# A change to a kernel

A Trainium2 kernel in Tile for eight cores. Each change is traced through the code before it is run; then its result is given, and at the end why.

## The reference

~~~python
import math, functools
import jax, jax.numpy as jnp
from jax import lax
import numpy as np
D_MODEL = 4096
BATCH = 1
SEQ = 256
DEPTH = 1
CHUNK = 64
LEFT_CHUNKS = 8
BAND = LEFT_CHUNKS + 1
ATT_WIDTH = D_MODEL // 2
CONV_WIDTH = D_MODEL - ATT_WIDTH
N_HEADS = 16
HEAD_DIM = ATT_WIDTH // N_HEADS
MAX_REL = 256
CONV_K = 31
PLE_DIM = 256
EPS = 1e-6
NEG_INF = -1e30
IN_COLS = 4 * ATT_WIDTH + 3 * CONV_WIDTH
kernel_name = "hymba_chunked_attn_conformer_conv_block"
def rms_norm(x, g):
    xf = x.astype(jnp.float32)
    y = xf * lax.rsqrt(jnp.mean(xf * xf, axis=-1, keepdims=True) + EPS)
    return (y * g.astype(jnp.float32)).astype(x.dtype)
def layer_norm(x, g, b):
    xf = x.astype(jnp.float32)
    mu = jnp.mean(xf, axis=-1, keepdims=True)
    xc = xf - mu
    var = jnp.mean(xc * xc, axis=-1, keepdims=True)
    y = xc * lax.rsqrt(var + EPS) * g.astype(jnp.float32) + b.astype(jnp.float32)
    return y.astype(x.dtype)
def rel_bias(table):
    i = np.arange(CHUNK)[:, None, None]
    j = np.arange(BAND)[None, :, None]
    k = np.arange(CHUNK)[None, None, :]
    dist = (LEFT_CHUNKS - j) * CHUNK + i - k
    idx = np.clip(dist, -MAX_REL, MAX_REL) + MAX_REL
    return table[:, idx].astype(jnp.float32)
def chunked_attention(q, k, v, table):
    B, T, H, Dh = q.shape
    NC = T // CHUNK
    qc = (q * (Dh ** -0.5)).reshape(B, NC, CHUNK, H, Dh)
    pad = ((0, 0), (LEFT_CHUNKS * CHUNK, 0), (0, 0), (0, 0))
    kc = jnp.pad(k, pad).reshape(B, NC + LEFT_CHUNKS, CHUNK, H, Dh)
    vc = jnp.pad(v, pad).reshape(B, NC + LEFT_CHUNKS, CHUNK, H, Dh)
    s = jnp.stack(
        [jnp.einsum('bcqhd,bckhd->bhcqk', qc, kc[:, j:j + NC],
                    preferred_element_type=jnp.float32) for j in range(BAND)],
        axis=4)
    s = s + rel_bias(table)[None, :, None]
    valid = (np.arange(NC)[:, None] - LEFT_CHUNKS + np.arange(BAND)[None, :]) >= 0
    s = jnp.where(valid[None, None, :, None, :, None], s, NEG_INF)
    pr = jax.nn.softmax(s.reshape(B, H, NC, CHUNK, BAND * CHUNK), axis=-1)
    pr = pr.reshape(B, H, NC, CHUNK, BAND, CHUNK).astype(v.dtype)
    o = functools.reduce(
        lambda acc, t: acc + t,
        [jnp.einsum('bhcqk,bckhd->bcqhd', pr[:, :, :, :, j], vc[:, j:j + NC]) for j in range(BAND)])
    return o.reshape(B, T, H * Dh)
def conv_module(a, g, w_dw, b_dw, ln_g, ln_b, w_pw, b_pw):
    u = a * jax.nn.sigmoid(g)
    u = jnp.pad(u, ((0, 0), (CONV_K - 1, 0), (0, 0)))
    u = lax.conv_general_dilated(
        u, w_dw[:, None, :], window_strides=(1,), padding='VALID',
        dimension_numbers=('NWC', 'WIO', 'NWC'),
        feature_group_count=CONV_WIDTH) + b_dw
    u = jax.nn.silu(layer_norm(u, ln_g, ln_b))
    return u @ w_pw + b_pw
def setup_float32(seed: int = 0) -> dict:
    key = jax.random.key(0)
    ks = jax.random.split(key, 20)
    n = jax.random.normal
    f = jnp.float32
    return {
        "x": n(ks[0], (BATCH, SEQ, D_MODEL), f),
        "p": n(ks[1], (DEPTH, BATCH, SEQ, PLE_DIM), f),
        "norm_in_g": 1.0 + 0.05 * n(ks[2], (DEPTH, D_MODEL), f),
        "w_in": n(ks[3], (DEPTH, D_MODEL, IN_COLS), f) * D_MODEL ** -0.5,
        "rel_table": 0.1 * n(ks[4], (DEPTH, N_HEADS, 2 * MAX_REL + 1), f),
        "w_dw": n(ks[5], (DEPTH, CONV_K, CONV_WIDTH), f) * CONV_K ** -0.5,
        "b_dw": 0.02 * n(ks[6], (DEPTH, CONV_WIDTH), f),
        "conv_ln_g": 1.0 + 0.05 * n(ks[7], (DEPTH, CONV_WIDTH), f),
        "conv_ln_b": 0.02 * n(ks[8], (DEPTH, CONV_WIDTH), f),
        "w_pw": n(ks[9], (DEPTH, CONV_WIDTH, CONV_WIDTH), f) * CONV_WIDTH ** -0.5,
        "b_pw": 0.02 * n(ks[10], (DEPTH, CONV_WIDTH), f),
        "attn_out_g": 1.0 + 0.05 * n(ks[11], (DEPTH, ATT_WIDTH), f),
        "conv_out_g": 1.0 + 0.05 * n(ks[12], (DEPTH, CONV_WIDTH), f),
        "w_out": n(ks[13], (DEPTH, D_MODEL, D_MODEL), f) * D_MODEL ** -0.5,
        "ple_norm_g": 1.0 + 0.05 * n(ks[14], (DEPTH, D_MODEL), f),
        "w_ple_gate": n(ks[15], (DEPTH, D_MODEL, D_MODEL), f) * D_MODEL ** -0.5,
        "b_ple_gate": 0.02 * n(ks[16], (DEPTH, D_MODEL), f),
        "w_ple": n(ks[17], (DEPTH, PLE_DIM, D_MODEL), f) * PLE_DIM ** -0.5,
        "final_g": 1.0 + 0.05 * n(ks[18], (D_MODEL,), f),
    }
def reference_float32(x, p, norm_in_g, w_in, rel_table, w_dw, b_dw, conv_ln_g, conv_ln_b,
              w_pw, b_pw, attn_out_g, conv_out_g, w_out, ple_norm_g, w_ple_gate,
              b_ple_gate, w_ple, final_g):
    B, T, _ = x.shape
    h = x
    for i in range(DEPTH):
        xn = rms_norm(h, norm_in_g[i])
        proj = xn @ w_in[i]
        q, k, v, z_a, a_c, g_c, z_c = jnp.split(
            proj, np.cumsum([ATT_WIDTH] * 4 + [CONV_WIDTH] * 2)[:6].tolist(), axis=-1)
        shp = (B, T, N_HEADS, HEAD_DIM)
        y_a = chunked_attention(q.reshape(shp), k.reshape(shp), v.reshape(shp), rel_table[i])
        y_a = rms_norm(y_a, attn_out_g[i]) * jax.nn.silu(z_a)
        y_c = conv_module(a_c, g_c, w_dw[i], b_dw[i], conv_ln_g[i], conv_ln_b[i], w_pw[i], b_pw[i])
        y_c = rms_norm(y_c, conv_out_g[i]) * jax.nn.silu(z_c)
        h = h + jnp.concatenate([y_a, y_c], axis=-1) @ w_out[i]
        gate = jax.nn.sigmoid(rms_norm(h, ple_norm_g[i]) @ w_ple_gate[i] + b_ple_gate[i])
        h = h + gate * (p[i] @ w_ple[i])
    return rms_norm(h, final_g)
_drawn_inputs = setup_float32
def setup_float32(seed=0):
    import zlib
    import numpy as np
    out = dict(_drawn_inputs(seed))
    spreads = {}
    factors = {'b_dw': 3.814,
     'conv_ln_g': 2.827,
     'conv_ln_b': 8.0,
     'b_pw': 5.087,
     'attn_out_g': 3.434,
     'conv_out_g': 3.451,
     'ple_norm_g': 27.21,
     'b_ple_gate': 64.0}
    for name, (base, spread) in spreads.items():
        noise = np.random.default_rng([zlib.crc32(name.encode()), seed]).standard_normal(out[name].shape)
        drawn = base * np.exp(spread * noise) if base else spread * noise
        out[name] = __import__('jax').numpy.asarray(drawn.astype(out[name].dtype))
    for name, factor in factors.items():
        out[name] = (out[name] * factor).astype(out[name].dtype)
    return out
def setup_inputs():
    return {k: jnp.asarray(v).astype(jnp.bfloat16) for k, v in setup_float32(0).items()}
def reference(**inputs):
    out = reference_float32(**{k: v.astype(jnp.float32) for k, v in inputs.items()})
    return jax.tree.map(lambda v: v.astype(jnp.bfloat16), out)
~~~

## The kernel

This version passes the check below. Parts that the changes do not touch are left out, as marked.

~~~python
import concourse.bass as bass
import concourse.tile as tile
from concourse import mybir
from concourse.kernels.custom_comms.operand import DstId, remote_transfer
from concourse.libnrt import PhysicalAddress, get_dma_mask_from_physical, logical_to_physical_core_id
from concourse.masks import make_identity
BF = mybir.dt.bfloat16
F32 = mybir.dt.float32
AF = mybir.ActivationFunctionType
ALU = mybir.AluOpType
AX = mybir.AxisListType
ENG = mybir.EngineType
CORES = ("core_a", "core_b", "hbm")
EPS = 1e-6
NEG = -1e30
def input_shard_spec():
    return {
        "rel_table": (None, CORES, None),
        "w_dw": (None, None, CORES),
        "b_dw": (None, CORES),
        "conv_ln_g": (None, CORES),
        "conv_ln_b": (None, CORES),
# ... lines 23 to 33 left out
def kernel(tc: tile.TileContext, ins: dict, outs: list) -> None:
    nc = tc.nc
    out = outs[0]
    with (
        tc.sbuf_pool(name="const", bufs=1) as cp,
        tc.sbuf_pool(name="wgt", bufs=1) as wp,
        tc.sbuf_pool(name="work", bufs=1) as sb,
        tc.psum_pool(name="ps", bufs=1) as pp,
    ):
        _body(tc, nc, ins, out, cp, wp, sb, pp)
def _body(tc, nc, ins, out, cp, wp, sb, pp):
    x = ins["x"][0]
    w_in = ins["w_in"][0]
    def ct(shape, dt, name):
        return cp.tile(shape, dt, name=name, tag=name)
    def wt(shape, dt, name, tag=None, bufs=1):
        return sb.tile(shape, dt, name=name, tag=tag or name, bufs=bufs)
    def acc(name):
        return pp.tile([128, 512], F32, name=name, tag="acc", bufs=5)
    def trp(shape, dt, name):
        return pp.tile(shape, dt, name=name, tag="tr", bufs=3)
    def wchunk(shape, name):
        return wp.tile(shape, BF, name=name, tag="w", bufs=19)
# ... lines 57 to 59 left out
    ya_full = ct([128, 8, 520], BF, "ya_all")
    ya_all = ya_full[:, :, 0:516]
    yc_full = ct([128, 8, 520], BF, "yc_all")
    yc_all = yc_full[:, :, 0:516]
# ... lines 64 to 66 left out
    h_all = [s_full, h1_all]
    o_all = [ya_full[:], yc_full[:]]
    with (
        tc.manual_schedule(engines={ENG.PE, ENG.SP, ENG.DVE, ENG.Activation, ENG.Pool}),
        tc.collective(
            replica_groups=[list(range(8))],
            shared_outs=[t[:] for t in (xr, st_all, s_full, ya_full, yc_full, h1_all)],
            sems=10,
        ) as cc,
    ):
        def exchange(i, dst, src):
            inc = cc.remote_dma_broadcast_einops(
                dst[:].bitcast(mybir.dt.uint16) if dst.dtype == BF else dst[:], src[:].bitcast(mybir.dt.uint16) if src.dtype == BF else src[:], remote_sem=cc.sems[i], repeat="R p f -> S p R f"
            )
            cc.wait_inc(cc.sems[i], inc, acquire=[dst[:]])
        vec0 = ct([20, 128], BF, "vec0")
        warm = ct([128, 512], BF, "warm")
        nc.vector.memset(warm[:], 0.0)
        wps = acc("warm_ps")
        def warm_up(n):
            for _ in range(n):
                nc.tensor.matmul(wps[:], lhsT=warm[:, 0:128], rhs=warm[:], start=True, stop=True)
# ... lines 89 to 92 left out
        def load_x(ci):
            xc = wt([128, 2, 512], BF, f"xs{ci}", "xs", 5)
            cols = slice(ci * 512, ci * 512 + 512) if ci < 2 else bass.ds(own0 + (ci - 2) * 512, 512)
            (nc.scalar if ci < 2 else nc.sync).dma_start(out=xc[:], in_=x[:, cols].rearrange("(t p) k -> p t k", p=128))
            if ci == 0:
                nc.scalar.dma_start(out=vec0[0:8, :], in_=ins["norm_in_g"][0, 0:1024].rearrange("(a b) -> a b", b=128))
            xs.append(xc)
        def rows_of(ci):
            return ci * 512 if ci < 2 else own0 + (ci - 2) * 512 if ci < 5 else oth0 + (ci - 5) * 512
        def w_rows(ci, n, col):
            r = rows_of(ci)
            return w_in[slice(r, r + n) if ci < 2 else bass.ds(r, n), bass.ds(pid * 256 + col, 256)].rearrange("(c p) n -> p c n", p=128)
        def gate_dma(dma, behind):
            if behind is not None:
                tc.add_manual_dep(dma.ins, behind.ins.name, mybir.DependencyInfo(mybir.DependencyClass.Sync, mybir.DependencyReason.DATA),
                                  reason="the exchange goes first")
        def load_wa(ci, behind=None):
            wc = wchunk([128, 4, 512], f"wa{ci}")
            for g in range(2):
                if ci == 0:
                    for c in (2 * g, 2 * g + 1):
                        rows = w_in[c * 128:(c + 1) * 128, bass.ds(pid * 256 + 8192, 256)]
                        rows = bass.AP(rows.tensor, rows.offset, [rows.ap[0], [2048, 2], [1, 256]])
                        nc.sync.dma_start(out=wc[:, c, :].rearrange("p (g n) -> p g n", n=256), in_=rows)
                    continue
                if ci != 5:
                    gate_dma(nc.sync.dma_start(out=wc[:, :, g * 256:(g + 1) * 256], in_=w_rows(ci, 512, 8192 + 2048 * g)), None if g else behind)
            wa.append(wc)
            if ci == 5:
                load_wa5(0)
        def load_wa5(half, behind=None):
            for g in range(2):
                rows = w_in[bass.ds(rows_of(5) + half * 256, 256), bass.ds(pid * 256 + 8192 + 2048 * g, 256)]
                gate_dma(nc.sync.dma_start(out=wa[5][:, 2 * half:2 * half + 2, g * 256:(g + 1) * 256], in_=rows.rearrange("(c p) n -> p c n", p=128)),
                         None if g else behind)
        load_x(0)
        load_x(1)
        tanh0 = ct([128, 1], F32, "tanh0")
        nc.scalar.activation(tanh0[:], warm[:, 0:1], AF.Tanh)
        pid = nc.sync.partition_id()
        half = pid % 2
        own0 = half * 1536 + 1024
        oth0 = half * (-1536) + 2560
        for ci in range(5):
            if ci > 1:
                load_x(ci)
            if ci != 2:
                load_wa(ci if ci < 2 else ci - 1)
            if ci == 1:
                nc.sync.dma_start(out=vec0[8:20, :], in_=ins["norm_in_g"][0, bass.ds(own0, 1536)].rearrange("(a b) -> a b", b=128))
        load_wa(4)
        load_wa(5)
        omsg = [ct([128, 520], BF, f"omsg{t}") for t in range(2)]
        for m in omsg:
            nc.gpsimd.memset(m[:, 516:518].bitcast(F32), 0.0)
            nc.gpsimd.memset(m[:, 518:520].bitcast(F32), 4096 * EPS / 8)
        antid = ct([128, 128], BF, "antid")
        nc.gpsimd.memset(antid[:], 0.0)
        nc.gpsimd.affine_select(out=antid[:], in_=antid[:], compare_op=ALU.not_equal, fill=1.0,
                                base=-127, pattern=[[1, 128]], channel_multiplier=1)
        for t in (ya_full, yc_full):
            nc.gpsimd.memset(t[:, :, 516:520], 0.0)
        onesb = ct([128, 1], BF, "onesb")
        nc.vector.memset(onesb[:], 1.0)
        mhalf = ct([128, 2], F32, "mhalf")
        nc.vector.memset(mhalf[:], -0.5)
        vec1 = ct([78, 128], BF, "vec1")
        nc.gpsimd.dma_start(out=vec1[0:62, :], in_=ins["w_dw"][0].rearrange("k (j p) -> (k j) p", p=128))
        row = 62
        vrow = {}
        for nm in ("b_dw", "conv_ln_g", "conv_ln_b", "b_pw", "attn_out_g", "conv_out_g", "ple_norm_g"):
            n = ins[nm].shape[1] // 128
            nc.gpsimd.dma_start(out=vec1[row:row + n, :], in_=ins[nm][0].rearrange("(a b) -> a b", b=128))
            vrow[nm] = row
            row += n
        def load_in(name, base, behind=None, cs=range(4), tiles=None):
            tiles = [] if tiles is None else tiles
            for c in cs:
                t = wchunk([128, 8, 256], f"{name}{c}")
                for lo, ci in ((0, 4), (4, 5)) if c == 2 else ((0, 2 * c),):
                    n = 4 if c == 2 else 8
                    gate_dma(nc.sync.dma_start(out=t[:, lo:lo + n, :], in_=w_rows(ci, n * 128, base)), behind if c == cs[0] and lo == 0 else None)
                tiles.append(t)
            return lambda kt: tiles[kt // 8][:, kt % 8, :]
        def load_512(name, w, cs, behind=None):
            for c in cs:
                t = wchunk([128, 4, 512], f"{name}{c}")
                gate_dma(nc.sync.dma_start(out=t[:], in_=w[c * 512:(c + 1) * 512, :].rearrange("(c p) n -> p c n", p=128)), behind if c == cs[0] else None)
                big[name].append(t)
        def load_gate(side, cs, behind=None):
            for c in cs:
                if side == 0:
                    big["wg"].append(wchunk([128, 4, 512], f"wg{c}"))
                cols = slice(side * 256, side * 256 + 256)
                gate_dma(nc.sync.dma_start(out=big["wg"][c][:, :, cols], in_=ins["w_ple_gate"][0, c * 512:(c + 1) * 512, cols].rearrange("(c p) n -> p c n", p=128)),
                         behind if c == cs[0] else None)
        big = {"wo": [], "wg": []}
        wo = lambda kt: big["wo"][kt // 4][:, kt % 4, :]
# ... lines 191 to 196 left out
        gin = ct([128, 20], F32, "gin")
        def load_gin(lo, n):
            gin_ps = trp([128, 20], BF, f"gin_ps{lo}")
            nc.tensor.transpose(gin_ps[:, 0:lo + n], vec0[0:lo + n, :], ident[0:lo + n, 0:lo + n])
            nc.vector.tensor_copy(gin[:, lo:lo + n], gin_ps[:, lo:lo + n])
        def chip_of(arm):
            me = arm.logical % 8
            return me, [logical_to_physical_core_id(arm.logical - me + r, arm.node_id_4 & 1, trn_type="TRN2") for r in range(8)]
        def send_pair():
            u16 = mybir.dt.uint16
            for arm in tc.SwitchCoreId([ENG.Pool], n=256):
                me, chip = chip_of(arm)
                to = PhysicalAddress.from_phys(chip[me ^ 1])
                mask = get_dma_mask_from_physical(chip[me], chip[me ^ 1])
                assert mask == 0xffff
                cc.remote_dma_fused([remote_transfer(
                    dst_ids=[DstId(rid=to.rid, pnc=to.pnc)], dma_engine_mask=mask,
                    remote_sem=cc.sems[9].sem, src=xo[:].bitcast(u16), dst=xr[:].bitcast(u16))])
            cc.wait_inc(cc.sems[9], 16, acquire=[xr[:]])
        def xpose(kt):
            ci, q = kt // 4, kt % 4
            if kt in (0, 8):
                load_gin(kt, 12 if kt else 8)
            tp = trp([128, 256], BF, f"xtp{kt}")
            for t in range(2):
                nc.tensor.transpose(tp[:, t * 128:(t + 1) * 128], xs[ci][:, t, q * 128:(q + 1) * 128], ident[:])
            to = xT[kt][:] if kt < 8 else xT[kt]
            if kt % 2 and kt < 8:
                nc.scalar.activation(to, tp[:], AF.Copy, scale=gin[:, kt:kt + 1])
            else:
                nc.vector.tensor_scalar(out=to, in0=tp[:], scalar1=gin[:, kt:kt + 1], scalar2=None, op0=ALU.mult)
        def squares(ci):
            dst, at = (ssq, ci) if ci < 2 else (ssq_own, ci - 2)
            for t in range(2):
                jk = wt([128, 512], BF, f"sqj{ci}_{t}", "sqj", 2)
                nc.scalar.activation(jk[:], xs[ci][:, t, :], AF.Square, accum_out=dst[:, t, at:at + 1])
        def rsqrt_cols(name, ssum, n, width=2):
            ms = wt([128, width], F32, name + "_ms")
            nc.vector.tensor_scalar(out=ms[:], in0=ssum, scalar1=1.0 / n, scalar2=EPS, op0=ALU.mult, op1=ALU.add)
            r = wt([128, width], F32, name)
            nc.gpsimd.tensor_tensor(out=r[:], in0=ms[:], in1=mhalf[:, 0:width], op=ALU.pow)
            return r
        def bcast_prep(name, r, w):
            r2 = wt([128, 2, w], BF, name + "_2")
            nc.vector.tensor_copy(r2[:, 0, :], r[:])
            nc.vector.tensor_tensor(out=r2[:, 1, :], in0=r[:], in1=r2[:, 0, :], op=ALU.subtract)
            wide = wt([128, 2 * w, 128], BF, name + "_w")
            nc.vector.tensor_copy(wide[:], r2[:].rearrange("p a b -> p (a b)").unsqueeze(2).broadcast_to([128, 2 * w, 128]))
            return wide
        def bcast_rows(ps, wide, w):
            for i in range(w):
                for part in range(2):
                    nc.tensor.matmul(ps[:, i * 128:(i + 1) * 128], lhsT=wide[:, part * w + i, :], rhs=ident[:],
                                     start=(part == 0), stop=(part == 1))
        hank = [ct([128, 256], BF, f"hank{h}") for h in range(2)]
        p_sb = ct([128, 2, 256], BF, "p_sb")
        b_bc = ct([128, 512], BF, "b_bc")
        gf_bc = ct([128, 512], BF, "gf_bc")
        def load_small():
            for h in range(2):
                base = ins["rel_table"][0, h:h + 1, 129:385]
                ap = bass.AP(base.tensor, base.offset, [[1, 128], [1, 256]])
                nc.sync.dma_start(out=hank[h][:], in_=ap)
            nc.sync.dma_start(out=p_sb[:], in_=ins["p"][0, 0].rearrange("(t p) k -> p t k", p=128))
            nc.sync.dma_start(out=b_bc[:], in_=ins["b_ple_gate"][0:1, :].broadcast_to([128, 512]))
            nc.sync.dma_start(out=gf_bc[:], in_=ins["final_g"][:].unsqueeze(0).broadcast_to([128, 512]))
        w = {}
        XT = lambda k: xT[k][:] if k < 8 else xT[k]
        def break_loads():
            w["q"] = load_in("wq", 0)
            w["k"] = load_in("wk", 2048)
            w["v"] = load_in("wv", 4096)
            w["za"] = load_in("wza", 6144)
            load_small()
            w["zc0"] = wchunk([128, 8, 256], "wzc0")
            nc.sync.dma_start(out=w["zc0"][:, 0:4, :], in_=w_rows(0, 512, 12288))
        ag = [acc(f"ag{i}") for i in range(4)]
        def ag_mm(k):
            for i in range(4):
                nc.tensor.matmul(ag[i][:, 0:256], lhsT=wa[k // 4][:, k % 4, i * 128:(i + 1) * 128], rhs=XT(k),
                                 start=(k == 0), stop=(k == 31))
# ... lines 278 to 285 left out
        for kt in range(8, 20, 2):
# ... lines 287 to 290 left out
            if kt < 18:
                ag_mm(6 + (kt - 8) // 2)
        last = nc.vector.tensor_reduce(out=xo[:, 3072:3076].bitcast(F32), in_=ssq_own[:], axis=AX.X, op=ALU.add)
        send_pair()
        load_wa5(1, last)
        for ci in range(6, 8):
            load_wa(ci)
# ... lines 298 to 309 left out
        nc.tensor.transpose(vec_ps[:], vec1[:], ident[0:78, 0:78])
        vec = ct([128, 78], F32, "vec")
        nc.vector.tensor_copy(vec[:], vec_ps[:])
        hv = ct([128, 4], F32, "hv")
        r0 = vrow["conv_ln_g"]
        nc.vector.tensor_scalar(out=hv[:], in0=vec[:, r0:r0 + 4], scalar1=0.5, scalar2=None, op0=ALU.mult)
        def vcol(nm, j):
            return vec[:, vrow[nm] + j:vrow[nm] + j + 1]
        def proj_T(name, w, j, ps=None, kts=range(32)):
            ps = ps or acc(name)
            for kt in kts:
                nc.tensor.matmul(ps[:, 0:256], lhsT=w(kt)[:, j * 128:(j + 1) * 128], rhs=XT(kt), start=(kt == 0), stop=(kt == 31))
            return ps
        qT, kT, v = [], [], []
        q0 = proj_T("q0", wq, 0, kts=range(6))
# ... lines 325 to 328 left out
        upad = ct([128, 2, 286], F32, "upad")
        nc.gpsimd.memset(upad[:, :, 0:30], 0.0)
        for j in (1, 0):
            gh = wt([128, 256], F32, f"gh{j}", "f1", 5)
# ... lines 333 to 346 left out
        for i in range(16):
            for j, dst, ks in chains:
                if i < len(ks):
                    taps.append((j, dst, ks[i], i == 0))
        def run_taps(n):
            for j, dst, k, first in [taps.pop(0) for _ in range(min(n, len(taps)))]:
                src = upad[:, j, k:k + 256]
                w = vec[:, 2 * k + j:2 * k + j + 1]
                if k == 0:
                    nc.vector.tensor_scalar(out=dst, in0=src, scalar1=w, scalar2=vcol("b_dw", j), op0=ALU.mult, op1=ALU.add)
                elif first:
                    nc.vector.tensor_scalar(out=dst, in0=src, scalar1=w, scalar2=None, op0=ALU.mult)
                else:
                    nc.vector.scalar_tensor_tensor(out=dst, in0=src, scalar=w, in1=dst, op0=ALU.mult, op1=ALU.add)
        for k in range(11, 31):
            dst = cpool2 if k % 2 else cpool
            pr = dst if k < 13 else wt([128, 256], F32, f"pr{k}", "pr", 3)
            nc.scalar.activation(pr[:], upad[:, 1, k:k + 256], AF.Copy, scale=vec[:, 2 * k + 1:2 * k + 2])
            if k >= 13:
                nc.gpsimd.tensor_tensor(out=dst[:], in0=dst[:], in1=pr[:], op=ALU.add)
        nc.gpsimd.tensor_tensor(out=cpool[:], in0=cpool[:], in1=cpool2[:], op=ALU.add)
        run_taps(5)
        proj_T("q0", wq, 0, q0, range(6, 20))
        q1 = proj_T("q1", wq, 1, None, range(16))
        for j, (ps, kts) in enumerate(((q0, range(20, 32)), (q1, range(16, 32)))):
            proj_T(f"q{j}", wq, j, ps, kts)
            t = ct([128, 256], BF, f"qT{j}")
            nc.vector.scalar_tensor_tensor(out=t[:], in0=ps[:, 0:256], scalar=128 ** -0.5, in1=rb[:], op0=ALU.mult, op1=ALU.mult)
            qT.append(t)
            run_taps(11)
        for j in range(2):
            ps = proj_T(f"k{j}", wk, j)
            t = ct([128, 256], BF, f"kT{j}")
            nc.vector.tensor_tensor(out=t[:], in0=ps[:, 0:256], in1=rb[:], op=ALU.mult)
            kT.append(t)
            run_taps(11)
        run_taps(100)
        nc.gpsimd.tensor_tensor(out=cacc[:, 1, :], in0=cacc[:, 1, :], in1=cpool[:], op=ALU.add)
        nc.scalar.copy(ub[:, 1, :], cacc[:, 1, :])
        nc.scalar.activation(usq[:, 1, :], cacc[:, 1, :], AF.Square)
# ... lines 387 to 389 left out
        def v_mm(t, ps, kts):
            for kt in kts:
                nc.tensor.matmul(ps[:, 0:256], lhsT=XT(kt)[:, t * 128:(t + 1) * 128], rhs=wv(kt), start=(kt == 0), stop=(kt == 31))
        def v_out(t, ps):
            vt = ct([128, 256], BF, f"v{t}")
            nc.scalar.activation(vt[:], ps[:, 0:256], AF.Copy, scale=rx[:, t:t + 1])
            v.append(vt)
        vps = [acc("v0"), acc("v1")]
        v_mm(0, vps[0], range(32))
        v_mm(1, vps[1], range(19))
        st_ps = trp([128, 4], F32, "st_ps")
        for t in range(2):
            for i, src in enumerate((ub, usq)):
                for j in range(2):
                    nc.tensor.matmul(st_ps[:, 2 * i + t:2 * i + t + 1], lhsT=src[:, j, t * 128:(t + 1) * 128], rhs=onesb[:],
                                     start=(j == 0), stop=(j == 1))
        st = ct([128, 4], F32, "st")
        for h in range(2):
            nc.gpsimd.memset(hank[h][0:64, 0:64], NEG)
        stcopy = nc.vector.tensor_copy(st[:], st_ps[:])
        exchange(0, st_all, st)
        gate_dma(nc.sync.dma_start(out=w["zc0"][:, 4:8, :], in_=w_rows(1, 512, 12288)), stcopy)
        wzc = load_in("wzc", 12288, None, range(1, 4), [w["zc0"]])
        wpw_t = []
        wpw = lambda kt: wpw_t[kt // 8][:, kt % 8, :]
        for c in range(2):
            t = wchunk([128, 8, 256], f"wpw{c}")
            nc.sync.dma_start(out=t[:], in_=ins["w_pw"][0, c * 1024:(c + 1) * 1024, :].rearrange("(c p) n -> p c n", p=128))
            wpw_t.append(t)
        v_mm(1, vps[1], range(19, 32))
        v_out(0, vps[0])
# ... lines 421 to 438 left out
        rl = wt([128, 4], F32, "rl")
        nc.gpsimd.tensor_tensor(out=rl[:, 0:2], in0=ms[:], in1=mhalf[:, 0:2], op=ALU.pow)
        nc.vector.scalar_tensor_tensor(out=rl[:, 2:4], in0=mean[:], scalar=-1.0, in1=rl[:, 0:2], op0=ALU.mult, op1=ALU.mult)
        rows_l = bcast_prep("rbl", rl, 4)
# ... lines 443 to 462 left out
        def normalize():
            for h in range(2):
                for t in range(2):
                    n = 128 * (t + 1)
                    rs = wt([128, 1], F32, f"rs{h}{t}", "rs", 4)
                    nc.vector.reciprocal(rs[:], sms[h, t][:])
                    pn = wt([128, 256], BF, f"pn{h}{t}", "pn", 4)
                    nc.vector.tensor_scalar(out=pn[:, 0:n], in0=pes[h, t][:, 0:n], scalar1=rs[:], scalar2=None, op0=ALU.mult)
                    P[h, t] = pn
        def gated_z(name, w, j, g, between=None):
            if between is None:
                ps = proj_T(f"{name}{j}", w, j)
            else:
                ps = proj_T(f"{name}{j}", w, j, None, range(16))
                between()
# ... lines 478 to 482 left out
            zg = wt([128, 256], F32, f"{name}zg{j}", "f1", 5)
            nc.vector.tensor_scalar(out=zg[:], in0=zh[:], scalar1=vcol(g, j), scalar2=None, op0=ALU.mult)
            z = ct([128, 256], F32, f"{name}z{j}")
            nc.vector.scalar_tensor_tensor(out=z[:], in0=th[:], scalar=1.0, in1=zg[:], op0=ALU.add, op1=ALU.mult)
            return z
        def out_message(name, pairs, dst_all, slot, z, bias):
            msg = ct([128, 516], BF, f"msg_{name}")
            sq = wt([128, 512], BF, f"sq_{name}")
            for j, ps in enumerate(pairs):
                cs = slice(j * 256, (j + 1) * 256)
                if bias is None:
                    nc.scalar.activation(sq[:, cs], ps[:, 0:256], AF.Square)
                    nc.vector.tensor_tensor(out=msg[:, cs], in0=ps[:, 0:256], in1=z[j][:], op=ALU.mult)
                else:
                    nc.scalar.activation(sq[:, cs], ps[:, 0:256], AF.Square, bias=vcol(bias, j))
                    nc.vector.scalar_tensor_tensor(out=msg[:, cs], in0=ps[:, 0:256], scalar=vcol(bias, j), in1=z[j][:], op0=ALU.add, op1=ALU.mult)
            return msg, sq
        def send_message(name, msg, sq, dst_all, slot):
            sp = trp([128, 2], F32, f"sps_{name}")
            for t in range(2):
                for j in range(2):
                    nc.tensor.matmul(sp[:, t:t + 1], lhsT=sq[:, j * 256 + t * 128:j * 256 + (t + 1) * 128], rhs=onesb[:],
                                     start=(j == 0), stop=(j == 1))
            done = nc.vector.tensor_copy(msg[:, 512:516].bitcast(F32), sp[:])
            exchange(slot, dst_all, msg)
            return done
        def layer_norm():
            ln_ps = trp([128, 512], F32, "ln_ps")
# ... lines 511 to 526 left out
        PT = {}
        def transpose_P():
            for h in range(2):
                tp = trp([128, 384], BF, f"ptp{h}")
                nc.tensor.transpose(tp[:, 0:128], P[h, 0][:, 0:128], ident[:])
                nc.tensor.transpose(tp[:, 128:256], P[h, 1][:, 0:128], ident[:])
                nc.tensor.transpose(tp[:, 256:384], P[h, 1][:, 128:256], ident[:])
                t_ = wt([128, 384], BF, f"pt{h}", "pt", 2)
                nc.scalar.copy(t_[:], tp[:])
                PT[h] = t_
        za.append(gated_z("za", wza, 1, "attn_out_g"))
        transpose_P()
        O, am = [], []
        def attend():
            for h in range(2):
                ps = acc(f"o{h}")
                vh_ = [v[k][:, h * 128:(h + 1) * 128] for k in range(2)]
                nc.tensor.matmul(ps[:, 0:128], lhsT=vh_[0], rhs=PT[h][:, 0:128], start=True, stop=True)
                nc.tensor.matmul(ps[:, 128:256], lhsT=vh_[0], rhs=PT[h][:, 128:256], start=True, stop=False)
                nc.tensor.matmul(ps[:, 128:256], lhsT=vh_[1], rhs=PT[h][:, 256:384], start=False, stop=True)
                O.append(ps)
            am.extend(out_message("a", O, ya_all, 2, za, None))
        zc = [gated_z("zc", wzc, 0, "conv_out_g", attend)]
        amsg, asq = am
        adone = send_message("a", amsg, asq, ya_all, 2)
        load_512("wo", ins["w_out"][0], range(4, 6), behind=adone)
        xloc = ct([128, 2, 512], BF, "xloc")
        nc.sync.dma_start(out=xloc[:], in_=x[:, bass.ds(pid * 512, 512)].rearrange("(t p) k -> p t k", p=128))
        load_512("wo", ins["w_out"][0], range(6, 7))
        zc.append(gated_z("zc", wzc, 1, "conv_out_g"))
        C = []
        for j in range(2):
            ps = acc(f"pw{j}")
            for kt in range(16):
                nc.tensor.matmul(ps[:, 0:256], lhsT=wpw(kt)[:, j * 128:(j + 1) * 128], rhs=s_all[:, kt // 2, (kt % 2) * 256:(kt % 2 + 1) * 256],
                                 start=(kt == 0), stop=(kt == 15))
            C.append(ps)
        cmsg, csq = out_message("c", C, yc_all, 3, zc, "b_pw")
        def out_proj(name, src, t, k0, ps=None, kts=range(16)):
            ps = ps or acc(name)
            for kt in kts:
                o = (kt % 2) * 256 + t * 128
                nc.tensor.matmul(ps[:], lhsT=src[:, kt // 2, o:o + 128], rhs=wo(k0 + kt), start=(kt == 0), stop=(kt == 15))
            return ps
        def msg_rstd(name, src):
            s = wt([128, 2], F32, name + "_s")
            nc.vector.tensor_reduce(out=s[:], in_=src[:, :, 512:516].bitcast(F32).rearrange("p r c -> p c r"), axis=AX.X, op=ALU.add)
            return rsqrt_cols(name, s[:], 2048)
        ra = msg_rstd("ra", ya_all)
        PA0 = out_proj("pa0", ya_all, 0, 0, kts=range(4))
        cdone = send_message("c", cmsg, csq, yc_all, 3)
        load_512("wo", ins["w_out"][0], range(7, 8), behind=cdone)
        wple = ct([128, 2, 512], BF, "wple")
        nc.sync.dma_start(out=wple[:], in_=ins["w_ple"][0].rearrange("(c p) n -> p c n", p=128))
        load_gate(0, range(6))
        out_proj("pa0", ya_all, 0, 0, PA0, range(4, 16))
        PA1 = out_proj("pa1", ya_all, 1, 0, kts=range(8))
        rc = msg_rstd("rc", yc_all)
        hb, hmsg = [], []
        def h_first(t, PA):
            t1 = wt([128, 512], F32, f"h1_{t}", "big", 2)
            nc.vector.scalar_tensor_tensor(out=t1[:], in0=PA[:], scalar=ra[:, t:t + 1], in1=xloc[:, t, :], op0=ALU.mult, op1=ALU.add)
            return t1
        def h_second(t, PC, t1):
            b = ct([128, 512], BF, f"hb{t}")
            nc.vector.scalar_tensor_tensor(out=b[:], in0=PC[:], scalar=rc[:, t:t + 1], in1=t1[:], op0=ALU.mult, op1=ALU.add)
            hb.append(b)
            m = ct([128, 514], BF, f"hmsg{t}")
            jk = wt([128, 512], BF, f"hj{t}", "sqj", 2)
            nc.scalar.activation(jk[:], b[:], AF.Square, accum_out=m[:, 512:514].bitcast(F32))
            hmsg.append(m)
        def h_send(t):
            tp = trp([128, 512], BF, f"htp{t}")
            for j in range(4):
                cs = slice(j * 128, (j + 1) * 128)
                nc.tensor.transpose(tp[:, cs], hb[t][:, cs], ident[:])
            for j in range(4):
                cs = slice(j * 128, (j + 1) * 128)
                last = nc.vector.tensor_scalar(out=hmsg[t][:, cs], in0=tp[:, cs], scalar1=vcol("ple_norm_g", j), scalar2=None, op0=ALU.mult)
            exchange(4 + t, h_all[t], hmsg[t])
            return last
        t10 = h_first(0, PA0)
        PC0 = out_proj("pc0", yc_all, 0, 16)
        h_second(0, PC0, t10)
        out_proj("pa1", ya_all, 1, 0, PA1, range(8, 11))
        hdone = h_send(0)
        load_gate(0, range(6, 8), hdone)
        load_gate(1, range(2))
        out_proj("pa1", ya_all, 1, 0, PA1, range(11, 16))
        t11 = h_first(1, PA1)
        PC1 = out_proj("pc1", yc_all, 1, 16)
        h_second(1, PC1, t11)
        ple = []
        for t in range(2):
            ps = acc(f"ple{t}")
            for c in range(2):
                nc.tensor.matmul(ps[:], lhsT=pT[:, c * 256 + t * 128:c * 256 + (t + 1) * 128], rhs=wple[:, c, :], start=(c == 0), stop=(c == 1))
            e = ct([128, 512], F32, f"ple{t}")
            nc.scalar.activation(e[:], ps[:], AF.Copy, scale=0.5)
            ple.append(e)
        def gate_mm(t, cs, ps, kts):
            for kt in kts:
                j = kt % 4
                nc.tensor.matmul(ps[:, 0:cs.stop - cs.start], lhsT=h_all[t][:, kt // 4, j * 128:(j + 1) * 128], rhs=wg(kt)[:, cs],
                                 start=(kt == 0), stop=(kt == 31))
        def rh_of(t):
            s = wt([128, 1], F32, f"rh{t}_s")
            nc.vector.tensor_reduce(out=s[:], in_=h_all[t][:, :, 512:514].bitcast(F32).rearrange("p r c -> p c r"), axis=AX.X, op=ALU.add)
            return rsqrt_cols(f"rh{t}", s[:], 4096, 1)
        cols = [[slice(0, 256), slice(256, 512)], [slice(0, 128), slice(128, 384), slice(384, 512)]]
        def gate(t, c, ps, rh):
            cs = cols[t][c]
            w = cs.stop - cs.start
            n = f"{t}{c}"
            gp = wt([128, 256], F32, f"gp{n}", "f1", 5)
            nc.vector.scalar_tensor_tensor(out=gp[:, 0:w], in0=ps[:, 0:w], scalar=rh[:], in1=b_bc[:, cs], op0=ALU.mult, op1=ALU.add)
            th = wt([128, 256], F32, f"gt{n}", "th", 2)
            nc.scalar.activation(th[:, 0:w], gp[:, 0:w], AF.Tanh, scale=0.5)
            t2 = wt([128, 256], F32, f"t2{n}", "f1", 5)
            nc.vector.scalar_tensor_tensor(out=t2[:, 0:w], in0=th[:, 0:w], scalar=1.0, in1=ple[t][:, cs], op0=ALU.add, op1=ALU.mult)
            h2 = wt([128, 256], F32, f"h2{n}", "f1", 5)
            nc.vector.tensor_tensor(out=h2[:, 0:w], in0=t2[:, 0:w], in1=hb[t][:, cs], op=ALU.add)
            m = omsg[t]
            jk = wt([128, 512], BF, f"oj{n}", "sqj", 2)
            nc.scalar.activation(jk[:, 0:w], h2[:, 0:w], AF.Square, accum_out=m[:, 512 + 2 * c:514 + 2 * c].bitcast(F32))
            return nc.vector.scalar_tensor_tensor(out=m[:, cs], in0=h2[:, 0:w], scalar=64.0, in1=gf_bc[:, cs], op0=ALU.mult, op1=ALU.mult)
        def send_out(t, lo, hi, slot):
            dst, src = o_all[t].bitcast(mybir.dt.uint16), omsg[t][:].bitcast(mybir.dt.uint16)
            for arm in tc.SwitchCoreId([ENG.Pool], n=256):
                me, chip = chip_of(arm)
                to = PhysicalAddress.from_phys(chip[0])
                cc.remote_dma_fused([remote_transfer(
                    dst_ids=[DstId(rid=to.rid, pnc=to.pnc)], dma_engine_mask=get_dma_mask_from_physical(chip[me], chip[0]),
                    remote_sem=cc.sems[slot].sem, src=src[:, lo:hi], dst=dst[:, me, lo:hi])])
                if me == 0:
                    arrivals = sum(bin(get_dma_mask_from_physical(c, chip[0])).count("1") for c in chip)
                    cc.wait_inc(cc.sems[slot], arrivals, acquire=[o_all[t][:, :, lo:hi]])
        def final_rstd(t):
            s = wt([128, 1], F32, f"rf{t}_s")
            nc.vector.tensor_reduce(out=s[:], in_=o_all[t][:, :, 512:520].bitcast(F32), axis=AX.XY, op=ALU.add)
            r = wt([128, 1], F32, f"rf{t}")
            nc.gpsimd.tensor_tensor(out=r[:], in0=s[:], in1=mhalf[:, 0:1], op=ALU.pow)
            return r
        def final_store(t, rf, eng, r0, nr, behind=None):
            ob = wchunk([128, 4, 512], f"ob{t}_{r0}")
            dst, src = ob[:, 0:nr, :], o_all[t][:, r0:r0 + nr, 0:512]
            if eng == "a":
                nc.scalar.activation(dst, src, AF.Copy, scale=rf[:])
            else:
                (nc.vector if eng == "v" else nc.gpsimd).tensor_scalar(out=dst, in0=src, scalar1=rf[:], scalar2=None, op0=ALU.mult)
            gate_dma(nc.sync.dma_start(out=out[0, t * 128:(t + 1) * 128, r0 * 512:(r0 + nr) * 512], in_=dst), behind)
        G = {}
        def gate_block(t, c, kts=range(32)):
            if (t, c) not in G:
                G[t, c] = acc(f"g{t}{c}")
            gate_mm(t, cols[t][c], G[t, c], kts)
        gate_block(0, 0, range(4))
        hdone = h_send(1)
        load_gate(1, range(2, 8), hdone)
        rh0 = rh_of(0)
        gate_block(0, 0, range(4, 32))
        gate(0, 0, G[0, 0], rh0)
        rh1 = rh_of(1)
        gate_block(1, 0)
        gate(1, 0, G[1, 0], rh1)
        gate_block(0, 1)
        gate(0, 1, G[0, 1], rh0)
        send_out(0, 0, 520, 6)
        gate_block(1, 1)
        gate(1, 1, G[1, 1], rh1)
        send_out(1, 0, 384, 7)
        rf0 = final_rstd(0)
        gate_block(1, 2)
        final_store(0, rf0, "v", 0, 2)
        odone = gate(1, 2, G[1, 2], rh1)
        send_out(1, 384, 520, 8)
        final_store(0, rf0, "v", 2, 2, odone)
        final_store(0, rf0, "v", 4, 2)
        final_store(0, rf0, "a", 6, 2)
        rf1 = final_rstd(1)
        final_store(1, rf1, "v", 0, 1)
        final_store(1, rf1, "v", 1, 2)
        final_store(1, rf1, "a", 3, 2)
        final_store(1, rf1, "v", 5, 2)
        final_store(1, rf1, "v", 7, 1)
~~~

## The check

Each version is built for the chip and then run in the instruction-level simulator with its race detector on. The run must end, and the outputs must be finite and agree with the reference within bounds. A version can fail by a data race, a semaphore race, a deadlock, NaN or inf, wrong values, a read of memory that it has not written, or a refusal by the build. The simulator fills memory that was never written with NaN and refuses most reads of bytes that still belong to an earlier tile. Tile gives a tile its slot at its first write; tiles of one tag take their slots in the order in which the code first writes them, while other ready work may be reordered; a deadlock over slots is found when the kernel is built. The race detector takes semaphore waits and drains, with what follows from them, as order. Queue order serves between TensorE's matmuls and transposes, except in the row-tile case below; on another engine it does not order a compute instruction's write after an earlier compute instruction's read, whatever the distance. It also counts as data races, when nothing orders them, two engines on one PSUM bank and 32-partition quadrant, reads included; two matmuls from different row tiles of one tiling mode into one bank and quadrant; and two Pool instructions in which different Q7 cores both read or both write the same 16 partitions, the cores being counted from each operand's start partition. A wait on an engine's compute instruction covers its earlier compute instructions. Most reads of SBUF or PSUM bytes last written under another tensor's name are refused, padding included.

## Change 1, to the kernel above

~~~diff
--- before.py
+++ after.py
@@ -600,29 +600,35 @@
             for j in range(4):
                 cs = slice(j * 128, (j + 1) * 128)
                 nc.tensor.transpose(tp[:, cs], hb[t][:, cs], ident[:])
-            for j in range(4):
+            r0 = vrow["ple_norm_g"]
+            last = nc.vector.tensor_tensor(out=hmsg[t][:, 0:256].rearrange("p (j n) -> p j n", n=128), in0=tp[:, 0:256].rearrange("p (j n) -> p j n", n=128),
+                                           in1=vec[:, r0:r0 + 2].unsqueeze(2).broadcast_to([128, 2, 128]), op=ALU.mult)
+            for j in range(2, 4):
                 cs = slice(j * 128, (j + 1) * 128)
-                last = nc.vector.tensor_scalar(out=hmsg[t][:, cs], in0=tp[:, cs], scalar1=vcol("ple_norm_g", j), scalar2=None, op0=ALU.mult)
+                nc.scalar.activation(hmsg[t][:, cs], tp[:, cs], AF.Copy, scale=vcol("ple_norm_g", j))
             exchange(4 + t, h_all[t], hmsg[t])
             return last
         t10 = h_first(0, PA0)
         PC0 = out_proj("pc0", yc_all, 0, 16)
         h_second(0, PC0, t10)
-        out_proj("pa1", ya_all, 1, 0, PA1, range(8, 11))
+        out_proj("pa1", ya_all, 1, 0, PA1, range(8, 13))
         hdone = h_send(0)
         load_gate(0, range(6, 8), hdone)
         load_gate(1, range(2))
-        out_proj("pa1", ya_all, 1, 0, PA1, range(11, 16))
+        out_proj("pa1", ya_all, 1, 0, PA1, range(13, 16))
         t11 = h_first(1, PA1)
         PC1 = out_proj("pc1", yc_all, 1, 16)
         h_second(1, PC1, t11)
-        ple = []
+        ple, ple_ps = [], []
         for t in range(2):
             ps = acc(f"ple{t}")
             for c in range(2):
                 nc.tensor.matmul(ps[:], lhsT=pT[:, c * 256 + t * 128:c * 256 + (t + 1) * 128], rhs=wple[:, c, :], start=(c == 0), stop=(c == 1))
+            ple_ps.append(ps)
+        hdone = h_send(1)
+        for t in range(2):
             e = ct([128, 512], F32, f"ple{t}")
-            nc.scalar.activation(e[:], ps[:], AF.Copy, scale=0.5)
+            nc.scalar.activation(e[:], ple_ps[t][:], AF.Copy, scale=0.5)
             ple.append(e)
         def gate_mm(t, cs, ps, kts):
             for kt in kts:
@@ -634,32 +640,40 @@
             nc.vector.tensor_reduce(out=s[:], in_=h_all[t][:, :, 512:514].bitcast(F32).rearrange("p r c -> p c r"), axis=AX.X, op=ALU.add)
             return rsqrt_cols(f"rh{t}", s[:], 4096, 1)
         cols = [[slice(0, 256), slice(256, 512)], [slice(0, 128), slice(128, 384), slice(384, 512)]]
-        def gate(t, c, ps, rh):
+        def gate_steps(t, c, ps, rh):
             cs = cols[t][c]
             w = cs.stop - cs.start
             n = f"{t}{c}"
+            m = omsg[t]
             gp = wt([128, 256], F32, f"gp{n}", "f1", 5)
             nc.vector.scalar_tensor_tensor(out=gp[:, 0:w], in0=ps[:, 0:w], scalar=rh[:], in1=b_bc[:, cs], op0=ALU.mult, op1=ALU.add)
             th = wt([128, 256], F32, f"gt{n}", "th", 2)
             nc.scalar.activation(th[:, 0:w], gp[:, 0:w], AF.Tanh, scale=0.5)
+            yield
             t2 = wt([128, 256], F32, f"t2{n}", "f1", 5)
             nc.vector.scalar_tensor_tensor(out=t2[:, 0:w], in0=th[:, 0:w], scalar=1.0, in1=ple[t][:, cs], op0=ALU.add, op1=ALU.mult)
             h2 = wt([128, 256], F32, f"h2{n}", "f1", 5)
             nc.vector.tensor_tensor(out=h2[:, 0:w], in0=t2[:, 0:w], in1=hb[t][:, cs], op=ALU.add)
-            m = omsg[t]
+            yield
             jk = wt([128, 512], BF, f"oj{n}", "sqj", 2)
             nc.scalar.activation(jk[:, 0:w], h2[:, 0:w], AF.Square, accum_out=m[:, 512 + 2 * c:514 + 2 * c].bitcast(F32))
-            return nc.vector.scalar_tensor_tensor(out=m[:, cs], in0=h2[:, 0:w], scalar=64.0, in1=gf_bc[:, cs], op0=ALU.mult, op1=ALU.mult)
+            yield
+            nc.vector.scalar_tensor_tensor(out=m[:, cs], in0=h2[:, 0:w], scalar=64.0, in1=gf_bc[:, cs], op0=ALU.mult, op1=ALU.mult)
+        def gate(t, c, ps, rh):
+            for _ in gate_steps(t, c, ps, rh):
+                pass
         def send_out(t, lo, hi, slot):
             dst, src = o_all[t].bitcast(mybir.dt.uint16), omsg[t][:].bitcast(mybir.dt.uint16)
             for arm in tc.SwitchCoreId([ENG.Pool], n=256):
                 me, chip = chip_of(arm)
                 to = PhysicalAddress.from_phys(chip[0])
-                cc.remote_dma_fused([remote_transfer(
-                    dst_ids=[DstId(rid=to.rid, pnc=to.pnc)], dma_engine_mask=get_dma_mask_from_physical(chip[me], chip[0]),
-                    remote_sem=cc.sems[slot].sem, src=src[:, lo:hi], dst=dst[:, me, lo:hi])])
-                if me == 0:
-                    arrivals = sum(bin(get_dma_mask_from_physical(c, chip[0])).count("1") for c in chip)
+                if me:
+                    cc.remote_dma_fused([remote_transfer(
+                        dst_ids=[DstId(rid=to.rid, pnc=to.pnc)], dma_engine_mask=get_dma_mask_from_physical(chip[me], chip[0]),
+                        remote_sem=cc.sems[slot].sem, src=src[:, lo:hi], dst=dst[:, me, lo:hi])])
+                else:
+                    nc.gpsimd.tensor_copy(dst[:, 0, lo:hi], src[:, lo:hi])
+                    arrivals = sum(bin(get_dma_mask_from_physical(c, chip[0])).count("1") for c in chip[1:])
                     cc.wait_inc(cc.sems[slot], arrivals, acquire=[o_all[t][:, :, lo:hi]])
         def final_rstd(t):
             s = wt([128, 1], F32, f"rf{t}_s")
@@ -667,42 +681,48 @@
             r = wt([128, 1], F32, f"rf{t}")
             nc.gpsimd.tensor_tensor(out=r[:], in0=s[:], in1=mhalf[:, 0:1], op=ALU.pow)
             return r
-        def final_store(t, rf, eng, r0, nr, behind=None):
+        def final_store(t, rf, eng, r0, nr):
             ob = wchunk([128, 4, 512], f"ob{t}_{r0}")
             dst, src = ob[:, 0:nr, :], o_all[t][:, r0:r0 + nr, 0:512]
             if eng == "a":
                 nc.scalar.activation(dst, src, AF.Copy, scale=rf[:])
             else:
                 (nc.vector if eng == "v" else nc.gpsimd).tensor_scalar(out=dst, in0=src, scalar1=rf[:], scalar2=None, op0=ALU.mult)
-            gate_dma(nc.sync.dma_start(out=out[0, t * 128:(t + 1) * 128, r0 * 512:(r0 + nr) * 512], in_=dst), behind)
+            nc.sync.dma_start(out=out[0, t * 128:(t + 1) * 128, r0 * 512:(r0 + nr) * 512], in_=dst, cond=(pid == 0))
         G = {}
         def gate_block(t, c, kts=range(32)):
             if (t, c) not in G:
                 G[t, c] = acc(f"g{t}{c}")
             gate_mm(t, cols[t][c], G[t, c], kts)
-        gate_block(0, 0, range(4))
-        hdone = h_send(1)
         load_gate(1, range(2, 8), hdone)
         rh0 = rh_of(0)
-        gate_block(0, 0, range(4, 32))
+        gate_block(0, 0)
         gate(0, 0, G[0, 0], rh0)
         rh1 = rh_of(1)
+        gate_block(0, 1, range(8))
         gate_block(1, 0)
         gate(1, 0, G[1, 0], rh1)
-        gate_block(0, 1)
+        gate_block(0, 1, range(8, 32))
         gate(0, 1, G[0, 1], rh0)
         send_out(0, 0, 520, 6)
         gate_block(1, 1)
-        gate(1, 1, G[1, 1], rh1)
+        b11 = gate_steps(1, 1, G[1, 1], rh1)
+        next(b11)
+        rf0 = final_rstd(0)
+        next(b11)
+        final_store(0, rf0, "a", 0, 2)
+        next(b11)
+        next(b11, None)
         send_out(1, 0, 384, 7)
-        rf0 = final_rstd(0)
         gate_block(1, 2)
-        final_store(0, rf0, "v", 0, 2)
-        odone = gate(1, 2, G[1, 2], rh1)
+        b12 = gate_steps(1, 2, G[1, 2], rh1)
+        next(b12)
+        final_store(0, rf0, "v", 2, 2)
+        for _ in b12:
+            pass
         send_out(1, 384, 520, 8)
-        final_store(0, rf0, "v", 2, 2, odone)
         final_store(0, rf0, "v", 4, 2)
-        final_store(0, rf0, "a", 6, 2)
+        final_store(0, rf0, "v", 6, 2)
         rf1 = final_rstd(1)
         final_store(1, rf1, "v", 0, 1)
         final_store(1, rf1, "v", 1, 2)
~~~

### Trace

1. The hunks, in order.
   - `h_send`: four DVE multiplies become one DVE `tensor_tensor` on `tp[:, 0:256]` and two ScalarE copies on `tp[:, 256:512]`. It touches tag "tr" (a PSUM bank), `hmsg[t]` and `vec`.
   - The `pa1` ranges move from 8–11/11–16 to 8–13/13–16.
   - `h_send(1)` moves up between the `ple` matmuls and their evacuation (tag "acc").
   - `gate` becomes the generator `gate_steps` (tags "f1", "th", "sqj").
   - `send_out`: core 0 copies locally on Pool, and `arrivals` counts `chip[1:]`. It touches sems 6–8, `ya_full` and `yc_full`.
   - `final_store` loses `behind` and gains `cond=(pid == 0)`.
   - The tail is reordered: `g01` opens early, b11 and b12 interleave with stores, and store engines change.

2. `h_send` operands. `ple_norm_g` gives four rows, since 62 taps plus six vectors of 2 rows place it at 74 and `vec` has 78 columns. `vec[:, 74:76].unsqueeze(2).broadcast_to([128, 2, 128])` pairs with `tp[:, 0:256]` viewed as 2×128, so column j·128+n gets gain j. The loop j = 2, 3 uses columns 76 and 77. The `tensor_tensor` has one PSUM input and one SBUF input; the Trainium skill's PSUM page allows VectorE one tensor input from PSUM. Outputs go to SBUF bf16. All 512 columns are written once, and 512:514 come from `accum_out` in `h_second`. The local `r0` shadows only the outer name, which `vcol` does not use.

3. Can DVE and ScalarE read `tp` at once? The tile is 512 bf16, 1 KiB, one bank, so the two reads hit one bank and all four quadrants. The PSUM page of the Trainium skill says even two reads collide. Both are ordinary instructions on one Tile tensor, and Tile serializes any two engines on one bank within a tensor: the ScalarE copy at j = 2 waits for the DVE multiply. Manual scheduling fixes the queue order and does not remove those tracked waits. The earlier transposes are TensorE writes with the same tracking. This collision is closed.

4. Does the exchange see all of `hmsg[t]`? `exchange(4 + t, h_all[t], hmsg[t])` takes `src[:]`, so it depends on the DVE write, both ScalarE writes and the ScalarE accumulator output. The returned `last` is only the DVE instruction, but it serves solely as `behind` for weight loads, which read none of these bytes. Nothing is lost.

5. Accumulations. PA1 runs 0–7, 8–12, 13–15: sixteen steps, with start at 0 and stop at 15. `g01` runs 0–7 and later 8–31 in its own bank while `g10` fills another, so no `first_mm` clears the other's bits.

6. "acc" slots (5). First writes run pw0, pw1, pa0, pa1, pc0, pc1, ple0, ple1, g00, g01, g10, g11, g12. At g00 only ple0 and ple1 may still be held, with pc1 freed by `h_second(1)`. Could the evacuation of `ple` wait on g00? It sits on ScalarE behind the two `h_send(1)` copies, which need only htp1's transposes, and those precede g00 on TensorE. There is no cycle. g10 to g12 wait on gate reads of earlier blocks, all issued earlier in the code. htp1 is the next "tr" tile with three buffers.

7. Generator trips. For b11, the first `next` does gp and th, the second t2 and h2, the third the square, and the fourth the message multiply; it then ends and returns None. b12 takes one `next` and the loop does the rest. `gate` drains a full generator. So all of `omsg[1][:, 0:384]` is written before `send_out(1, 0, 384, 7)`, and 384:512 plus 516:518 before slot 8. "f1" takes three tiles a gate in unchanged order, and each is last read within its own gate.

8. Core 0's local copy. For slot 6, `src[:, 0:520]` has columns 0:512 from two gates, 512:516 from two accumulators, and 516:520 from the Pool memsets. The destination is `dst[:, 0, 0:520]` of `ya_full`, uint16 to uint16, SBUF to SBUF, legal for Pool; every uint16 is below 2^24, so an fp32 path is exact. Slots 7 and 8 cover 0:384 and 384:520 of `yc_full`. The bytes keep the same tensor name, and remote writers fill rows 1–7 only. All three copies start at partition 0, so each Q7 core stays on its own 16 partitions.

9. Can a reader miss that copy? `final_rstd(0)` reads `o_all[0][:, :, 512:520]` on DVE. The copy is a tracked Pool write, and `cc.wait_inc(... acquire=[o_all[t][:, :, lo:hi]])` follows on the same bytes. The skill warns that a sequencer instruction alone does not prove engine completion, but the copy carries its own tracked dependency, and the check lets a wait on an engine's compute instruction cover its earlier compute instructions. Earlier TensorE and DVE reads of `ya_full` are likewise tracked against the copy.

10. Semaphore totals. Cores 1–7 each add the bits of their mask, and core 0 sends nothing and expects the sum over `chip[1:]`. The totals agree, and each slot has its own semaphore.

11. Can a remote write reach core 0 while it still reads `ya_full` or `yc_full`? A peer sends slot 6 after `gate(0, 1)`. Its `gate_block(0, 1, range(8, 32))` follows `gate_block(1, 0)` on TensorE, which needs `h_all[1]` and thus core 0's `hmsg[1]`. That message needs PA1, PC1, `ra` and `rc`, the last readers. The early eight steps of `g01` do not finish the gate, so the order holds.

12. Cycles in the tail. On core 0, Pool waits on sem 6 and then runs the pow of `rf0`. DVE runs gp11, the reduce, then t2 and h2. ScalarE runs tanh, the store copy, then the square. Peers need nothing further from core 0 after exchange 5. Every wait points backwards in code order.

13. Stores. The "w" tiles number 46 before `ob0_0`; ob0_0 is index 46 and reuses the place of index 27 (`wzc3`), and the last, index 54, that of `wo5`. All were read long before. Row blocks are t0: 0–2, 2–4, 4–6, 6–8 and t1: 0–1, 1–3, 3–5, 5–7, 7–8, complete. `pid` is a value of the sync engine and the stores issue there, so `cond` uses a local value. Only core 0 gathers all rows, so only its store carries the answer. The builder's handling of `cond` is not printed.

14. No fault is certain or possible on the printed lines. The riskiest new access is the Pool copy into row 0 of `ya_full` inside one arm. It is closed by its tracked write and the acquire over the same bytes; the shared-bank reads are closed by Tile's bank tracking. The forecast is a pass, with residual doubt on `cond`.

Verdict before the run: it passes the check (chance of passing: 77 in 100).

### Result

The version passed the check.

## Why change 1 passed

A near version produced NaN or inf:

~~~text
concourse.bass_interp.WorkerFailure: Worker process crashed during simulation: 1 (exit code 1)
Worker 1 raised bass_rust.NonfiniteError: omsg1_169 has 4 nan elements, 0.022977941176470586%
~~~

From that version to this one:

~~~diff
--- before.py
+++ after.py
@@ -673,5 +673,5 @@
                         remote_sem=cc.sems[slot].sem, src=src[:, lo:hi], dst=dst[:, me, lo:hi])])
                 else:
-                    nc.gpsimd.tensor_copy(o_all[t][:, 0, lo:hi], omsg[t][:, lo:hi])
+                    nc.gpsimd.tensor_copy(dst[:, 0, lo:hi], src[:, lo:hi])
                     arrivals = sum(bin(get_dma_mask_from_physical(c, chip[0])).count("1") for c in chip[1:])
                     cc.wait_inc(cc.sems[slot], arrivals, acquire=[o_all[t][:, :, lo:hi]])
~~~

The easiest place to break was core 0's new local copy. `omsg[t]` is declared bf16, but columns 512:520 hold fp32 bits: `m[:, 512 + 2 * c:514 + 2 * c].bitcast(F32)` and the memset of `4096 * EPS / 8`. Read as bf16, the low half of an fp32 sum is an arbitrary 16-bit pattern, and it is a NaN when its exponent bits are all ones and its fraction bits are not all zero.

The near version copied `omsg[t][:, lo:hi]` as bf16. Its message gives 4 nan elements as 0.022977941176470586%, which is 4 of 17408 = 128 × 136. That is the slice 384:520 of the slot 8 call. The message names no instruction, but the two versions differ in this copy alone, and the remote send reads the same slice as uint16 in both, so the refused read is the Pool copy. The four fp32 words that each partition of `omsg[t]` carries are finite as fp32; only their bf16 view can hold NaN patterns.

`nc.gpsimd.tensor_copy(dst[:, 0, lo:hi], src[:, lo:hi])` uses the uint16 views made by `.bitcast(mybir.dt.uint16)`. No pattern is then a float, and every value is below 2^24, where the Trainium skill's VectorE page calls fp32 compute on integers exact. The rule, from the code and the message: bytes packed as fp32 in a bf16 tile can be NaN patterns under the bf16 view, and they move safely under an integer view. What a chip's bf16 copy does to such bits is not run.

The trace in hindsight. Step 8 decided it: it saw `uint16 to uint16` on both sides and the fp32 sums in the copied range, but named exactness as the reason and not the NaN patterns of a bf16 view.

Step 6 is false in "g10 to g12 wait on gate reads of earlier blocks": there are five g tiles (g00, g01, g10, g11, g12) for five buffers, so none needs a gate's slot; between them they take the slots of pa1, pc0, pc1, ple0 and ple1. Its "which need only htp1's transposes" is also too narrow: by step 3 the ScalarE copies wait for the DVE multiply on the same bank as well, which adds no cycle.

Step 12 is false in "Pool waits on sem 6": `cc.wait_inc` by default executes nothing; the DVE reduce in `final_rstd`, a later read of the acquired bytes, waits.

Step 13's slot indices rest on left-out loads of wo0 to wo3 and an unseen `break_loads()` call. The pass settles its doubt on `cond` for the simulator.

To carry over. When a remote send of a message tile is replaced by a local engine copy, check the dtype of the view: a bf16 tile that carries fp32 sums in some columns can hold NaN patterns under its bf16 view, and an integer view of the same width avoids them.
